# A change to a kernel

A Trainium2 kernel in raw Bass. Each change is traced through the code before it is run; then its result is given, and at the end why.

## The inputs

From the reference program:

~~~python
D_MODEL = 1024
BATCH = 1
SEQ = 512
DEPTH = 2
N_MIXERS = 2
D_FF = 2816
EPS = 1e-6
A_HEADS = 4
A_DK = 128
A_DV = 256
A_QK = A_HEADS * A_DK
A_V = A_HEADS * A_DV
A_CONV = 4
A_CHUNK = 64
A_PROJ = 2 * A_QK + 2 * A_V + 2 * A_HEADS
B_HEADS = 4
B_DH = 128
B_DV = 2 * B_DH
B_QK = B_HEADS * 2 * B_DH
B_V = B_HEADS * B_DV
B_PROJ = 2 * B_QK + B_V
ROPE_THETA = 500000.0
ROPE_DIM = B_DH // 4
Q_BLOCK = 128
N_A = (DEPTH + 1) // 2
N_B = DEPTH // 2
kernel_name = "hybrid_mlstm_diffattn_macaron_adaln"
_drawn_inputs = setup_inputs
def setup_inputs(seed: int = 0) -> dict:
    key = jax.random.key(seed)
    ks = jax.random.split(key, 24)
    f32 = jnp.float32
    def nrm(k, shape, scale):
        return jax.random.normal(k, shape, f32) * scale
    x = nrm(ks[0], (BATCH, SEQ, D_MODEL), 1.0)
    c = nrm(ks[1], (BATCH, D_MODEL), 1.0)
    offs = jax.random.randint(ks[2], (BATCH, 1), 0, 1024, dtype=jnp.int32)
    positions = (offs + jnp.arange(SEQ, dtype=jnp.int32)[None, :]).astype(jnp.int32)
    ada_w = nrm(ks[3], (DEPTH, D_MODEL, 9 * D_MODEL), 0.3 * D_MODEL ** -0.5)
    ada_base = jnp.zeros((DEPTH, 3, 3, D_MODEL), f32).at[:, :, 2, :].set(1.0)
    ada_b = (ada_base + nrm(ks[4], (DEPTH, 3, 3, D_MODEL), 0.02)).reshape(DEPTH, 9 * D_MODEL)
    norm_g = 1.0 + nrm(ks[5], (DEPTH, 3, D_MODEL), 0.02)
    ffn_w13 = nrm(ks[6], (DEPTH, 2, D_MODEL, 2 * D_FF), D_MODEL ** -0.5)
    ffn_w2 = nrm(ks[7], (DEPTH, 2, D_FF, D_MODEL), D_FF ** -0.5)
    a_w_in = nrm(ks[8], (N_A, D_MODEL, A_PROJ), D_MODEL ** -0.5)
    a_conv_w = nrm(ks[9], (N_A, A_CONV, 2 * A_QK), A_CONV ** -0.5)
    a_conv_b = nrm(ks[10], (N_A, 2 * A_QK), 0.02)
    i_bias = nrm(ks[11], (N_A, A_HEADS), 0.1)
    f_bias = jnp.linspace(3.0, 6.0, A_HEADS, dtype=f32)[None, :] + nrm(ks[12], (N_A, A_HEADS), 0.1)
    a_b_if = jnp.concatenate([i_bias, f_bias], axis=-1)
    a_norm_g = 1.0 + nrm(ks[13], (N_A, A_V), 0.02)
    a_w_out = nrm(ks[14], (N_A, A_V, D_MODEL), A_V ** -0.5)
    b_w_in = nrm(ks[15], (N_B, D_MODEL, B_PROJ), D_MODEL ** -0.5)
    b_lam = nrm(ks[16], (N_B, 4, B_DH), 0.1)
    b_norm_g = 1.0 + nrm(ks[17], (N_B, B_DV), 0.02)
    b_w_out = nrm(ks[18], (N_B, B_V, D_MODEL), B_V ** -0.5)
    final_g = 1.0 + nrm(ks[19], (D_MODEL,), 0.02)
    return {"x": x, "c": c, "positions": positions, "ada_w": ada_w, "ada_b": ada_b,
            "norm_g": norm_g, "ffn_w13": ffn_w13, "ffn_w2": ffn_w2,
            "a_w_in": a_w_in, "a_conv_w": a_conv_w, "a_conv_b": a_conv_b, "a_b_if": a_b_if,
            "a_norm_g": a_norm_g, "a_w_out": a_w_out,
            "b_w_in": b_w_in, "b_lam": b_lam, "b_norm_g": b_norm_g, "b_w_out": b_w_out,
            "final_g": final_g}
def setup_inputs(seed=0):
    import zlib
    import numpy as np
    out = dict(_drawn_inputs(seed))
    spreads = {}
    factors = {'a_conv_b': 8.0, 'a_norm_g': 12.773, 'b_norm_g': 23.937, 'final_g': 7.907}
    for name, (base, spread) in spreads.items():
        noise = np.random.default_rng([zlib.crc32(name.encode()), seed]).standard_normal(out[name].shape)
        drawn = base * np.exp(spread * noise) if base else spread * noise
        out[name] = __import__('jax').numpy.asarray(drawn.astype(out[name].dtype))
    for name, factor in factors.items():
        out[name] = (out[name] * factor).astype(out[name].dtype)
    return out
~~~

## The kernel

This version passes the check below. Parts that the changes do not touch are left out, as marked.

~~~python
import math
from contextlib import ExitStack
import numpy as np
import concourse.bass as bass
from concourse import mybir
F32 = mybir.dt.float32
F32R = mybir.dt.float32r
I32 = mybir.dt.int32
ALU = mybir.AluOpType
ACT = mybir.ActivationFunctionType
AX = mybir.AxisListType
P = 128
D = 1024
S = 512
FF = 2816
KT = D // P
FT = FF // P
ST = S // P
HEADS = 4
# ... lines 20 to 30 left out
SLOTS = 4
RAWS = 2
# ... lines 33 to 115 left out
def build_trunk(nc, x_rows, c_row, cols, gate_bias, rope_rows, positions, ada, w13, w2, wa, wb, out):
    ctx = ExitStack()
    with ctx:
# ... lines 119 to 129 left out
        h_hi = place("h_hi", [P, KT, S], F32R)
        h_lo = place("h_lo", [P, KT, S], F32R)
        arena_home = top[0]
        arena = place("arena", [P, 12, 512])
        raw = [arena[:, 2 * i:2 * i + 2, :].rearrange("p a s -> p (a s)") for i in range(2 * RAWS)]
        mod = at("mod", [P, KT, S], F32, arena_home + 8192)
        w_hi = [place(f"w_hi{i}", [P, 1024], F32R) for i in range(SLOTS)]
# ... lines 137 to 170 left out
        gbias = place("gbias", [HEADS, 2])
# ... lines 172 to 226 left out
        stats = ctx.enter_context(nc.psum_tensor("stats", [P, 2, S], F32))
        stat, aux = stats[:, 0, :], stats[:, 1, :]
        cond_bank = outp[:, :, :].rearrange("p a s -> p (a s)")
        raw_loaded = [sem(f"raw_loaded{i}") for i in range(2 * RAWS)]
        hi_ready = sem("hi_ready")
        lo_ready = sem("lo_ready")
        unit_done = sem("unit_done")
# ... lines 234 to 337 left out
        dve_step = sem("dve_step")
# ... lines 339 to 386 left out
        def _(sp):
            def load_unit(u, src, n=1024, after=None):
                base, more = u
                if 2 <= base < 4:
                    sp.dma_start(early_raw[base - 2][:, :], src).then_inc(early_raw_loaded[base - 2], 16)
                    return
                if base in (4, 5):
                    sp.wait_ge(lo_ready, base - 4 + 1)
                elif after is not None:
                    sp.wait_ge(lo_ready, after)
                elif base > 5:
                    sp.wait_ge(lo_ready, base + more - RAWS + 1)
                sp.dma_start(raw[base % RAWS][:, 0:n], src).then_inc(raw_loaded[base % RAWS], 16)
# ... lines 400 to 413 left out
            def ffn_fast(p):
# ... lines 415 to 422 left out
                def load_pair(j):
                    for part, buffer in enumerate(fast_raw(j)):
                        if j == 0:
                            sp.wait_ge(lo_ready, B - (B - 1 - buffer) % RAWS)
                        elif j == 1:
                            sp.wait_ge(t_lo_ready, 4 * (p + 1))
                        else:
                            sp.wait_ge(lo_ready, B + FAST_SLOTS * (j - 2) + 3)
# ... lines 431 to 456 left out
                sp.wait_ge(unit_done, W)
# ... lines 458 to 481 left out
            def spread_row(n, row, dst, ready, loaded):
# ... lines 483 to 485 left out
                sp.dma_start(dst[:, :, :], row_copy[n].unsqueeze(0).broadcast_to([P, HEADS, S])).then_inc(loaded, 16)
# ... lines 487 to 492 left out
            sp.wait_ge(av_done, HEADS)
# ... lines 494 to 507 left out
        def _(pool):
# ... lines 509 to 520 left out
            def first_low(u):
                pool.wait_ge(hi_ready, u + 1)
                src = raw[u] if u < 2 else early_raw[u - 2]
                pool.tensor_tensor(w_lo[u][:, :], src[:, :], w_hi[u][:, :].bitcast(F32), ALU.subtract)\
                    .then_inc(lo_ready, 1)
# ... lines 526 to 536 left out
            pool.wait_ge(lo_ready, 6)
# ... lines 538 to 543 left out
        def _(pe):
# ... lines 545 to 548 left out
            def block_of(s, n):
                return w_hi[s][:, n * P:(n + 1) * P], w_lo[s][:, n * P:(n + 1) * P]
# ... lines 551 to 553 left out
            def unit(base, more, bank):
                pe.wait_ge(lo_ready, base + more + 1)
                for k in range(KT):
                    last = three(bank, *block_of(base % SLOTS, k), h_hi[:, k, :], h_lo[:, k, :],
                                 k == 0, k == KT - 1)
                last.then_inc(unit_done, 1)
            def first_group(U, T, n):
                def product(s, k, half):
                    t = tok(half)
                    last = three(acc[:, s, t], *block_of((U + s) % SLOTS, k),
                                 h_hi[:, k, t], h_lo[:, k, t], k == 0, k == KT - 1)
                    if half == 1 and k == KT - 1:
                        last.then_inc(unit_done, 1)
                for half in range(2):
                    together = 3 if half else 2
                    side_by_side = KT - 2 if half else KT
                    for k in range(side_by_side):
                        pe.wait_ge(act_lo_ready, Q_IN[n] + 8 * half + k + 1)
                        for s in range(together):
                            if half == 0 and k == 0:
                                pe.wait_ge(lo_ready, U + s + 1)
# ... lines 575 to 580 left out
                    for s in range(together, 4):
                        if half == 0:
                            pe.wait_ge(lo_ready, U + s + 1)
# ... lines 584 to 588 left out
            def out_product(U, T, q, s, k, early=()):
                pe.wait_ge(act_lo_ready, q + k + 1)
                if k == 0:
                    pe.wait_ge(lo_ready, U + s + 1)
                    take_acc(T, s)
                y = early[k] if k < len(early) else (h_hi[:, k, :], h_lo[:, k, :])
                last = three(acc[:, s, :], *block_of((U + s) % SLOTS, k), *y, k == 0, k == KT - 1)
                if k == KT - 1:
                    last.then_inc(unit_done, 1)
# ... lines 598 to 603 left out
            def v_half(U, T, first):
                for m in range(4):
                    u = U + m
                    s = u % SLOTS
                    pe.wait_ge(lo_ready, u + 1)
# ... lines 609 to 615 left out
                    last.then_inc(unit_done, 1)
            def v_product(bank, tt, k, s):
                t, n = slice(tt * P, tt * P + P), k % 2 * 512
                return three(bank, h_hi[:, k, t], h_lo[:, k, t], w_hi[s][:, n:n + 512],
# ... lines 620 to 625 left out
            def opening_group():
                def product(s, k):
                    if k == 0:
                        pe.wait_ge(lo_ready, s + 1)
                        pe.wait_ge(x_kept_act, s + 1)
                    pe.wait_ge(act_lo_ready, k + 1)
                    last = three(acc[:, s, :], *block_of(s, k), h_hi[:, k, :], h_lo[:, k, :], k == 0, k == KT - 1)
                    if k == KT - 1:
                        last.then_inc(unit_done, 1)
# ... lines 635 to 655 left out
            def seven_products(p, j, more=0):
# ... lines 657 to 659 left out
                def lows(n):
                    pe.wait_ge(lo_ready, B + n + 1 + FAST_SLOTS * more)
                def term(bank, n, part, hi, lo, start):
                    s = (B + n) % SLOTS
                    for k in range(KT // 2):
                        c = slice(part * 512 + k * P, part * 512 + k * P + P)
                        last = three(bank, w_hi[s][:, c], w_lo[s][:, c], hi[:, k, :], lo[:, k, :],
                                     start and k == 0, k == KT // 2 - 1, onto=not start)
                    return last
                def block_of_h(rows, half):
                    k = slice(rows * KT // 2, (rows + 1) * KT // 2)
                    return h_hi[:, k, tok(half)], h_lo[:, k, tok(half)]
# ... lines 672 to 682 left out
                if j < 2:
                    for bank in (gate[:, 0, 0:H2], up[:, 0, 0:H2]):
                        pe.matmul(bank, w_hi[B % SLOTS][:, 0:P], h_hi[:, 0, 0:H2], start=True, stop=True)
                term(gate[:, 1, 0:H2], 0, 0, *block_of_h(0, 0), True).then_inc(tap_ready, 1)
                term(up[:, 1, 0:H2], 0, 1, *factor(T3, 2), True).then_inc(unit_done, 1)
# ... lines 688 to 690 left out
                term(gate[:, 0, 0:H2], 1, 0, *block_of_h(1, 0), False).then_inc(unit_done, 1)
# ... lines 692 to 694 left out
                term(up[:, 0, 0:H2], 2, 0, *factor(T4, 4), False).then_inc(unit_done, 1)
                lows(3)
                pe.wait_ge(tap_done, first + 3)
                term(gate[:, 1, 0:H2], 3, 0, *block_of_h(1, 1), False).then_inc(unit_done, 1)
            def ffn(p):
                U, T, W = U_FFN[p], T_FFN[p], W_FFN[p]
# ... lines 701 to 704 left out
                for i in range(PLAIN[p] // 2 - 1):
                    for k in range(4):
                        pe.wait_ge(acc_free[k], T[k] + 1 + i)
                        unit(U + 4 + k + 4 * i, 0, acc[:, k, :])
# ... lines 709 to 713 left out
                def out_tile(j, bank, t, use, more=0, hold=False, between=lambda m: None):
                    pe.wait_ge(out_free[bank], O_FFN[p][bank] + 1 + use + more)
                    for m in range(4):
                        base = W + 4 * j + m
                        pe.wait_ge(lo_ready, base + 1 + 8 * more)
                        pe.wait_ge(g_lo_ready, FT * p + W2_START[m] + W2_SPLIT[m])
                        for b in range(W2_SPLIT[m]):
                            kt = W2_START[m] + b
                            last = three(outp[:, bank, t], *block_of(base % SLOTS, b),
                                         g_hi[:, kt, t], g_lo[:, kt, t], kt == 0, kt == FT - 1)
                        if not hold:
                            last.then_inc(unit_done, 1)
# ... lines 726 to 734 left out
                n = N_FFN[p] + 1
                def norm_first_half(m):
                    if m == 0:
                        norm_sum(n, 0)
                out_tile(KT - 1, 0, tok(1), KT // 2, between=norm_first_half)
                if p == 3:
                    norm_sum(n, 1)
            def out_projection(U, T, O, n, early=()):
                for half in range(2):
                    t = tok(half)
                    for s in range(4, 8):
                        if half and s < 6:
                            pe.wait_ge(out_free[s - 4], O[s - 4] + 1)
                            bank = outp[:, s - 4, t]
                        else:
                            take_acc(T, s + 4 * half)
                            bank = acc[:, s % 4, t]
                        pe.wait_ge(lo_ready, U + s + 1)
                        for k in range(KT):
                            if half and s == 4 and k == 5:
                                norm_sum(n, 0)
                            y = [y[:, t] for y in early[k]] if k < len(early) else (h_hi[:, k, t], h_lo[:, k, t])
                            last = three(bank, *block_of((U + s) % SLOTS, k), *y, k == 0, k == KT - 1)
# ... lines 758 to 768 stand in the diff
                    last = pe.transpose(stat[:, 4 * j:4 * j + 4], rows[:, 2, j * P:(j + 1) * P],
                                        ident[0:HEADS, 0:HEADS])
                last.then_inc(u_turned, 1)
                v_half(U + 13, T, 12)
                def o_tile(t):
                    if t == 0:
                        pe.wait_ge(u_col_ready, 1)
                    else:
                        pe.wait_ge(a_o_ready, t)
                    unit(U + 17 + t, 0, stat[:, :])
                def scores(h):
                    for j in range(ST):
                        take_acc(T, 16 + 4 * h + j)
                        pe.matmul(acc[:, j, 0:S - j * P], a_qk[:, 4 + h, j * P:(j + 1) * P],
                                  a_qk[:, h, j * P:S], start=True, stop=True).then_inc(st_done, 1)
                def mix(h, between=()):
                    if h:
                        pe.wait_ge(den_read, h)
                    pe.wait_ge(weights_summed, h + 1)
                    pe.matmul(aux[:, 0:P], ones[:, :], a_wt[h % 2][:, 0:P], start=True, stop=True)
                    pe.matmul(aux[:, P:S], ones[:, :], a_ws[h % 2][:, :], start=True, stop=True)\
                      .then_inc(den_done, 1)
                    pe.wait_ge(out_free[0], O_A[0] + h + 1)
# ... lines 792 to 836 left out
                head_sum(2, aux)
# ... lines 838 to 849 left out
                def last_factor():
                    pe.wait_ge(a_factor_ready, 3)
                    spread_inverse(3, aux[:, :])
                out_first_group(U + 25, T_A_OUT, Q_A_OUT,
                                {(2, 2): lambda: spread_inverse(2, aux[:, :]), (3, 0): last_sum, (4, 0): last_factor},
                                first=2)
                out_projection(U + 25, T_A_OUT, O_A_OUT, 2, early)
            def mixer_b():
# ... lines 858 to 860 left out
                def chunk(c):
                    bank = acc[:, c % 2, :]
                    take_acc(T, 4 * (2 + c // 2) + c % 2)
                    if c < 12:
                        unit(U + 8 + c, 0, bank)
                        return
                    for k in range(KT):
                        u = U + 20 + k // 2
                        pe.wait_ge(lo_ready, u + 1)
                        last = v_product(bank, c - 12, k, u % SLOTS)
                        if c == 15 and k % 2:
                            last.then_inc(unit_done, 1)
# ... lines 873 to 917 left out
                def spread_inverse(h):
                    pe.wait_ge(b_inv_ready, h - 1)
                    pe.wait_ge(b_factor_ready, h)
                    pe.matmul(aux[:, :], ones[:, :], b_qk[:, 8 + 2 * h, :], start=True, stop=True)\
                      .then_inc(b_inv_spread, 1)
                chunk(0)
                for n in range(4 * HEADS):
# ... lines 925 to 927 left out
                    if n + 1 < 4 * HEADS:
# ... lines 929 to 949 left out
            pe.matmul(aux[:, 0:2], ones[:, :], lam_mul[:, :], start=True, stop=True).then_inc(lam_sum_done, 1)
# ... lines 951 to 964 left out
            pe.matmul(aux[:, :], ones[:, :], rstd[:, :], start=True, stop=True).then_inc(rstd_spread, 2)
# ... lines 966 to 972 left out
        def _(act):
            def high_part(base, more=0, n=1024):
# ... lines 975 to 978 left out
                else:
                    act.wait_ge(raw_loaded[base % RAWS], 16 * loads(base) + (16 // RAWS) * more)
                    act.wait_ge(unit_done, base + more - SLOTS + 1)
                src = early_raw[base - 2] if 2 <= base < 4 else raw[base % RAWS]
                act.activation(w_hi[base % SLOTS][:, 0:n], src[:, 0:n], ACT.Copy).then_inc(hi_ready, 1)
            def split_high(q, k, t=slice(0, S), bias=None, dst=None):
                act.wait_ge(src_ready, q + 1)
                if bias is None:
                    ins = act.activation(h_hi[:, k, t] if dst is None else dst, buf[k % 2][:, t], ACT.Copy)
                else:
                    ins = act.activation(h_hi[:, k, t], modulated_home(q, k)[:, t], ACT.Identity,
# ... lines 990 to 1016 left out
            def gate_of(p, f):
                u, j, F = U_FFN[p] + 2 * f, f % 2, FT * p + f
                act.wait_ge(unit_done, u + 1)
# ... lines 1020 to 1026 left out
            def fast_pairs(p):
# ... lines 1028 to 1040 left out
                def factor_high(j, n):
# ... lines 1042 to 1045 left out
                    act.wait_ge(unit_done, B + FAST_SLOTS * j + n - SLOTS + 1)
                    act.activation(slot(w_hi[(B + n) % SLOTS], n), two_factors(j, n), ACT.Copy).then_inc(hi_ready, 1)
# ... lines 1048 to 1052 left out
                def keep_shared(j):
                    act.wait_ge(unit_done, B + FAST_SLOTS * j + 1)
# ... lines 1055 to 1057 left out
                def fast_gate(j):
                    act.wait_ge(unit_done, B + FAST_SLOTS * (j + 1))
# ... lines 1060 to 1151 left out
            def mixer_a():
# ... lines 1153 to 1164 left out
                def o_gate(t):
                    act.wait_ge(unit_done, U + 17 + t + 1)
# ... lines 1167 to 1245 left out
            def mixer_b():
# ... lines 1247 to 1253 left out
                for t in range(4):
                    act.wait_ge(unit_done, U + t + 1)
# ... lines 1256 to 1258 left out
                def keep_chunk(c):
                    if c < 12:
                        act.wait_ge(unit_done, U + 8 + c + 1)
# ... lines 1262 to 1266 left out
                    else:
                        act.wait_ge(unit_done, U + 24)
# ... lines 1269 to 1301 left out
                def keep_factor(h):
                    act.wait_ge(b_inv_spread, h - 1)
                    act.activation(b_qk[:, 9 + 2 * h, :], aux[:, :], ACT.Copy).then_inc(b_factor_ready, 1)
                for n in range(4 * HEADS):
# ... lines 1306 to 1312 left out
                    if n == 14:
                        high_part(U + 24)
                        high_part(U + 25)
                        act.wait_ge(unit_done, U + 24)
# ... lines 1317 to 1337 left out
            act.dma_start(gbias[:, :], gate_bias).then_inc(small_loaded, 16)
# ... lines 1339 to 1405 left out
        def _(dve):
            chain = [0]
            def link(ins):
                chain[0] += 1
                ins.then_inc(dve_step, 1)
                dve.wait_ge(dve_step, chain[0])
            def colv(name, k, n=1):
                return col[:, COLS[name] + k:COLS[name] + k + n]
            def low_part(base, more=0, n=1024):
                dve.wait_ge(hi_ready, base + more + 1)
                s = base % SLOTS
                dve.tensor_tensor(w_lo[s][:, 0:n], raw[base % RAWS][:, 0:n],
                                  w_hi[s][:, 0:n].bitcast(F32), ALU.subtract).then_inc(lo_ready, 1)
            def lows(q, bias, make, t=slice(0, S)):
                def low(k):
                    dve.wait_ge(act_hi_ready, q + k + 1)
                    hi = h_hi[:, k, t].bitcast(F32)
                    if bias is None:
                        ins = dve.tensor_tensor(h_lo[:, k, t], buf[k % 2][:, t], hi, ALU.subtract)
                    else:
                        ins = dve.scalar_tensor_tensor(out=h_lo[:, k, t], in0=modulated_home(q, k)[:, t],
# ... lines 1427 to 1500 left out
            def add_square(r, i, t, more=0):
                dve.wait_ge(sq_done, SQ_BASE[r] + i + 1 + more)
                dve.wait_ge(sq_added, ADD_BASE[r] + i + 1 + more)
                dve.tensor_tensor(sumsq[:, t], sumsq[:, t], sq[:, t], ALU.add).then_inc(sq_added, 1)
            def ada_tile(src, by, total, done):
                dve.tensor_tensor_reduce(out=src, in0=src, in1=by, scale=1.0, scalar=0.0,
                                         op0=ALU.mult, op1=ALU.add, accum_out=total).then_inc(done, 1)
            def ada_bias(sl):
                dve.tensor_tensor(ada_v[:, sl, :], ada_sum[:, :], colv("ada_b", sl * KT, KT), ALU.add)\
# ... lines 1510 to 1523 left out
            def late_biases(p):
# ... lines 1525 to 1528 left out
                dve.tensor_tensor(ada_v[:, first:last, :], late_sum[:, 0:n, :],
                                  colv("ada_b", first * KT, n * KT).rearrange("p (a k) -> p a k", k=KT), ALU.add)\
                   .then_inc(ada_ready, n)
            def product(p, f):
                j, F = f % 2, FT * p + f
                dve.wait_ge(unit_done, U_FFN[p] + 2 * f + 2)
# ... lines 1535 to 1537 left out
            def product_low(p, f):
                dve.wait_ge(g_hi_ready, FT * p + f + 1)
                dve.tensor_tensor(g_lo[:, f, :], buf[f % 2][:, :], g_hi[:, f, :].bitcast(F32), ALU.subtract)\
                   .then_inc(g_lo_ready, 1)
            def fast_pairs(p):
                B, W, F, c = U_FAST[p], W_FFN[p], FAST_BEFORE[p], PLAIN[p] - 4
                U = U_FFN[p] + 2 * c
                def right_sum_of(i):
                    b11, b12, b22, b21 = (right_sum(t) for t in (T1, T3, T2, T4))
                    dst, one, other, op = ((b11, b11, b12, ALU.subtract), (b12, b22, b12, ALU.subtract),
                                           (b22, b22, b11, ALU.add), (b21, b22, b21, ALU.subtract))[i]
# ... lines 1549 to 1555 left out
                def right_low(i):
# ... lines 1557 to 1559 left out
                    if t == T2:
                        ins = dve.scalar_tensor_tensor(out=t_lo[t][:, :, :], in0=right_sum(t), scalar=-1.0, in1=hi,
                                                       op0=ALU.mult, op1=ALU.subtract)
                    else:
                        ins = dve.tensor_tensor(t_lo[t][:, :, :], right_sum(t), hi, ALU.subtract)
                    ins.then_inc(t_lo_ready, 1)
                def left_sum(j, n):
# ... lines 1567 to 1570 left out
                    if n == 0:
                        for part, buffer in enumerate((gate, up)):
                            count = loads(B + (B - buffer) % RAWS) if buffer < RAWS else HALF_BEFORE[p] + 1
                            count += j // 2
                            dve.wait_ge(raw_loaded[buffer], 16 * count)
                        if j:
                            dve.wait_ge(lo_ready, B + FAST_SLOTS * (j - 1) + 3)
                        else:
                            dve.wait_ge(t_lo_ready, 4 * (p + 1))
                        dve.tensor_tensor(arena[:, 8:10, :], arena[:, 2 * up + 1:2 * up + 3, :],
                                          arena[:, 2 * up:2 * up + 1, :].broadcast_to([P, 2, 512]), ALU.add)\
                           .then_inc(sums_ready, 1)
                    else:
                        dve.wait_ge(sums_ready, done + n)
                        if n == 2 and j:
                            dve.wait_ge(lo_ready, B + FAST_SLOTS * j)
                        a, b = ((8, 2 * gate), (10, 2 * gate + 1))[n - 1]
                        dve.tensor_tensor(arena[:, 9 + n, :], arena[:, a, :], arena[:, b, :], ALU.add)\
                           .then_inc(sums_ready, 1)
                def factor_low(j, n):
                    if j == FAST[p]:
                        low_part(W + n, 0, W2_SPLIT[n] * P)
                        return
                    dve.wait_ge(hi_ready, B + FAST_SLOTS * j + n + 1)
                    s = (B + n) % SLOTS
                    dve.tensor_tensor(slot(w_lo[s], n), two_factors(j, n), slot(w_hi[s], n).bitcast(F32), ALU.subtract)\
                       .then_inc(lo_ready, 1)
                def fast_product(j):
                    dve.wait_ge(unit_done, B + FAST_SLOTS * j + 3)
# ... lines 1600 to 1602 left out
                    dve.tensor_tensor(up[:, 0:4:3, :], up[:, 0:4:3, :],
                                      shared[j % 2][:, :].unsqueeze(1).broadcast_to([P, 2, H2]), ALU.add)\
# ... lines 1605 to 1609 left out
                low_part(U + 4)
                product(p, c)
                low_part(U + 5)
# ... lines 1613 to 1615 left out
                low_part(U + 6)
# ... lines 1617 to 1619 left out
                low_part(U + 7)
# ... lines 1621 to 1644 left out
                low_part(W + 2, 0, W2_SPLIT[2] * P)
                fast_product(FAST[p] - 1)
                product_low(p, FT - 1)
                low_part(W + 3, 0, W2_SPLIT[3] * P)
            def ffn(p):
# ... lines 1650 to 1652 left out
                for f in range(PLAIN[p] - 4):
                    u, tiles = U_FFN[p] + 2 * f, [(PLAIN_SLICES[f // 2], k) for k in range(KT)]
                    low_part(u + 4)
# ... lines 1656 to 1659 left out
                    low_part(u + 5)
# ... lines 1661 to 1663 left out
                dve.wait_ge(unit_done, W_FFN[p])
                dve.wait_ge(x_loaded, 16 * (p + 1))
                prepare_residual(r, 0.5)
                W = W_FFN[p]
                n2 = [w * P for w in W2_SPLIT]
                if p == 3:
                    with dve.Fori(0, KT // 2 - 1) as i:
                        for j in range(2):
                            for m in range(3):
                                low_part(W + 4 * (j + 1) + m, 8 * i, n2[m])
                            dve.wait_ge(unit_done, W + 4 * j + 4 + 8 * i)
                            residual(r, j, j, outp[:, j, :], out_free[j], more=2 * i, dyn=2 * i + j,
                                     unit=(W + 4 * (j + 1) + 3, 8 * i, n2[3]))
                else:
                    dve.wait_ge(cond_ready, 3 if p else 2)
                    for o in range(KT - 2):
                        for m in range(3):
                            low_part(W + 4 * (o + 1) + m, 0, n2[m])
                            for sl, k in late_tiles(p, o, m):
                                late_one(p, sl, k)
                        dve.wait_ge(unit_done, W + 4 * o + 4)
                        residual(r, o, o, outp[:, o % 2, :], out_free[o % 2], unit=(W + 4 * (o + 1) + 3, 0, n2[3]))
# ... lines 1686 to 1689 left out
                for m in range(3):
                    low_part(W + 4 * (KT - 1) + m, 0, n2[m])
# ... lines 1692 to 1696 left out
                dve.wait_ge(unit_done, W + 4 * (KT - 1))
                residual(r, KT - 2, KT - 2, outp[:, 0, :], out_free[0], unit=(W + 4 * (KT - 1) + 3, 0, n2[3]))
# ... lines 1699 to 1702 left out
                def update():
                    dve.wait_ge(unit_done, W + 4 * KT)
                    take_residual(KT - 1, outp[:, 0, tok(1)], out_free[0], tok(1))
                return update, lambda: add_square(r, KT, tok(1))
            def out_projection(U, r):
                prepare_residual(r, 1.0)
                for o in range(4):
                    dve.wait_ge(unit_done, U + o + 1)
                    residual(r, o, o, acc[:, o % 4, :], acc_free[o % 4], unit=(U + o + 4,))
                for o in range(4, KT):
                    dve.wait_ge(half_done, HALVES[r] + o - 4 + 1)
                    residual(r, o, o, acc[:, o % 4, tok(0)], acc_free[o % 4], tok(0))
                def update(o):
                    dve.wait_ge(unit_done, U + o + 1)
                    bank, free = (outp, out_free) if o < 6 else (acc, acc_free)
                    take_residual(o, bank[:, o % 4, tok(1)], free[o % 4], tok(1))
                return update, lambda o: add_square(r, o + 4, tok(1))
            def v_evac(U, dst, half, before):
                for m in range(3):
                    low_part(U + m + 4)
                for tt in range(2, 4):
                    if tt == 2:
                        dve.wait_ge(v_tile_done, before + 3)
                    else:
                        dve.wait_ge(unit_done, U + 4)
                    dve.tensor_copy(dst[:, tt, half * 512:half * 512 + 512], acc[:, tt, :])\
                       .then_inc(acc_free[tt], 1)
# ... lines 1730 to 1735 stand in the diff
                        dve.wait_ge(a_qk_ready, t - 1)
                    y, p = buf[t % 2], acc[:, t % 4, :]
                    tap = [colv("conv_w", TAPS * t + j) for j in range(TAPS)]
                    link(dve.tensor_scalar(y[:, :], p, tap[3], colv("conv_b", t), ALU.mult, ALU.add))
                    for back in range(1, TAPS):
                        ins = dve.scalar_tensor_tensor(out=y[:, back:S], in0=p[:, 0:S - back],
                                                       scalar=tap[3 - back], in1=y[:, back:S],
                                                       op0=ALU.mult, op1=ALU.add)
# ... lines 1744 to 1759 stand in the diff
                                         op0=ALU.mult, op1=ALU.min).then_inc(f_arg_ready, 1)
                low_part(U + 12)
                dve.wait_ge(dve_step, chain[0])
                dve.wait_ge(f_log_ready, 1)
                link(dve.tensor_tensor(R[7], R[4], R[6], ALU.subtract))
                link(dve.tensor_tensor_scan(R[1], rows_one[:, :], R[7], 0.0, ALU.mult, ALU.add))
                link(dve.tensor_tensor(R[2], R[0], R[1], ALU.subtract))
                link(dve.tensor_tensor_scan(R[3], R[2], R[2], 0.0, ALU.max, ALU.max))
                link(dve.tensor_scalar(R[4], R[3], -1.0, None, ALU.mult))
                dve.tensor_tensor(R[5], R[1], R[3], ALU.add).then_inc(m_rows_ready, 1)
                v_evac(U + 9, a_v, 0, 0)
                dve.wait_ge(u_turned, 1)
                dve.tensor_copy(u_col[:, :], stat[:, 0:ST * HEADS]).then_inc(u_col_ready, 1)
                def diagonal(h):
                    dve.wait_ge(neg_m_loaded, 16)
                    if h >= 2:
                        dve.wait_ge(decay_ready, h - 1)
                    dve.tensor_tensor(buf[h % 2][:, :].rearrange("p (j k) -> p j k", k=P),
                                      neg_m[:, h, :].rearrange("p (j k) -> p j k", k=P),
                                      mask_st[:, :].unsqueeze(1).broadcast_to([P, ST, P]), ALU.add)\
                       .then_inc(diag_ready, 1)
                def weights(h):
                    dve.wait_ge(decay_ready, h + 1)
# ... lines 1783 to 1788 left out
                    for j in range(1, ST):
# ... lines 1790 to 1794 left out
                        ins = dve.tensor_tensor(a_ws[h % 2][:, n:], w,
                                                a_wt[h % 2][:, WT_OFF[j]:WT_OFF[j] + S - j * P], ALU.add)
                        if j < ST - 1:
                            link(ins)
                    ins.then_inc(weights_summed, 1)
                def divisor(h):
                    dve.wait_ge(den_done, h + 1)
                    dve.wait_ge(exp_m_loaded, 16)
                    dve.scalar_tensor_tensor(out=rstd[:, :], in0=aux[:, :], scalar=-1.0, in1=exp_m[:, h, :],
                                             op0=ALU.mult, op1=ALU.max).then_inc(dve_step, 1)
                    chain[0] += 1
                    dve.wait_ge(dve_step, chain[0])
                    dve.tensor_tensor(rstd[:, :], aux[:, :], rstd[:, :], ALU.max).then_inc(den_read, 1)
                    dve.wait_ge(den_read, h + 1)
                    link(dve.reciprocal(sq[:, :], rstd[:, :]))
# ... lines 1810 to 1814 left out
                def gated(t):
                    dve.wait_ge(a_o_ready, t + 1)
                    dve.scalar_tensor_tensor(out=a_o[:, t, :], in0=a_o[:, t, :], scalar=1.0,
                                             in1=a_h[:, t, :], op0=ALU.add, op1=ALU.mult)\
                       .then_inc(gated_ready, 1)
                def pair(h):
                    dve.wait_ge(a_sq_ready, h + 1)
                    dve.tensor_tensor(a_qk[:, h, :], a_qk[:, h, :], a_qk[:, 4 + h, :], ALU.add)\
                       .then_inc(a_pair_ready, 1)
                def inverse(h):
                    cs = slice(ST * h, ST * h + ST)
                    dve.wait_ge(a_std_ready, h + 1)
                    link(dve.reciprocal(head_inv[:, cs], head_std[:, cs]))
# ... lines 1828 to 1831 left out
                link(dve.tensor_scalar(ag_col[:, :], colv("a_norm_g", 0, 8), 0.5, None, ALU.mult))
# ... lines 1833 to 1836 left out
                low_part(U + 21)
# ... lines 1838 to 1841 left out
                low_part(U + 22)
                diagonal(3)
                weights(2)
                low_part(U + 23)
                divisor(1)
                heads_out(1)
                low_part(U + 24)
                weights(3)
                low_part(U + 25)
# ... lines 1851 to 1856 left out
                low_part(U + 26)
# ... lines 1858 to 1862 left out
                low_part(U + 27)
# ... lines 1864 to 1872 left out
                def low(t):
                    lo, hi = (y_lo[t][:, :], y_hi[t][:, :]) if t < 2 else (h_lo[:, t, :], h_hi[:, t, :])
                    dve.wait_ge(act_hi_ready, Q_A_OUT + t + 1)
                    dve.tensor_tensor(lo, buf[t % 2][:, :], hi.bitcast(F32), ALU.subtract)\
# ... lines 1877 to 1885 left out
                low_part(U + 28)
# ... lines 1887 to 1904 left out
            def trig_angles():
                dve.wait_ge(pos_loaded, 16)
                link(dve.tensor_copy(trig_a[:, :], pos_i[:, :]))
                link(dve.tensor_scalar(trig_a[:, :], trig_a[:, :], rope_row[:, 0:1], None, ALU.mult))
            def trig_reduce(step):
                A, B = trig_a[:, :], trig_b[:, :]
                rounder = 1.5 * 2.0 ** 23
                link(dve.tensor_scalar(B, A, 1.0 / (step * TWO_PI), rounder, ALU.mult, ALU.add))
                link(dve.tensor_scalar(B, B, rounder, None, ALU.subtract))
                for part in two_pi_parts(step):
                    link(dve.scalar_tensor_tensor(out=A, in0=B, scalar=-part, in1=A,
                                                  op0=ALU.mult, op1=ALU.add))
            def trig_arguments():
                C, Sn, A, B = b_cos[:, :], b_sin[:, :], trig_a[:, :], trig_b[:, :]
                link(dve.tensor_scalar(A, A, math.pi * (1 - 2.0 ** -22), -math.pi * (1 - 2.0 ** -22),
                                       ALU.min, ALU.max))
                dve.tensor_scalar(Sn, A, rope_row[:, 1:2], None, ALU.mult).then_inc(trig_arg, 1)
                link(dve.scalar_tensor_tensor(out=B, in0=A, scalar=-1.0, in1=A, op0=ALU.mult, op1=ALU.min))
                dve.tensor_scalar(C, B, math.pi / 2, None, ALU.add).then_inc(trig_arg, 1)
            def mixer_b():
                U, T = U_B, T_B
                dve.wait_ge(lam_exp_ready, 1)
                link(dve.tensor_tensor(neg_lam[:, :], lam_exp[:, 1:2], lam_exp[:, 0:1], ALU.subtract))
                dve.tensor_scalar(neg_lam[:, :], neg_lam[:, :], LAM_INIT, None, ALU.subtract).then_inc(lam_ready, 1)
                dve.wait_ge(trig_ready, 2)
                dve.tensor_scalar(bg_col[:, :], colv("b_norm_g", 0, 2), 1.0 - LAM_INIT, None, ALU.mult)\
                   .then_inc(dve_step, 1)
                chain[0] += 1
                swap = [(n + HALF) % ROPE_DIM for n in range(ROPE_DIM)]
                def rope(t):
                    read_out(dve, T, t if t < 4 else 4 * (2 + (t - 4) // 2) + t % 2)
                    q = b_qk[0:ROPE_DIM, QK_TILE[t], :]
                    link(dve.stream_shuffle(b_rot[:, :], q, swap))
                    dve.tensor_tensor(b_tmp[:, :], q, b_cos[:, :], ALU.mult).then_inc(dve_step, 1)
                    chain[0] += 1
                    link(dve.tensor_tensor(b_rot[:, :], b_rot[:, :], b_sin[:, :], ALU.mult))
                    dve.tensor_tensor(q, b_tmp[:, :], b_rot[:, :], ALU.add).then_inc(rope_done, 1)
                    dve.wait_ge(rope_done, t + 1)
                def maxima(n):
# ... lines 1944 to 1946 left out
                    link(dve.tensor_tensor(diag, diag, mask_ts[:, :].unsqueeze(1).broadcast_to([P, 2, P]), ALU.add))
                    link(dve.tensor_reduce(row_max[:, n % 2, :], acc[:, 2:4, 0:(i + 1) * P], AX.X, ALU.max))
                    dve.tensor_scalar(neg_max[:, n % 2, :], row_max[:, n % 2, :], -1.0, None, ALU.mult)\
                       .then_inc(max_ready, 1)
                def combine(n):
# ... lines 1952 to 1956 left out
                    link(dve.reciprocal(inv, row_sum[:, n % 2, :]))
                    link(dve.tensor_tensor(inv[:, 1:2], inv[:, 1:2], neg_lam[:, :], ALU.mult))
                    link(dve.tensor_scalar(pr[:, 1, 0:N], pr[:, 1, 0:N], inv[:, 1:2], None, ALU.mult))
                    dve.scalar_tensor_tensor(out=pr[:, 0, 0:N], in0=pr[:, 0, 0:N], scalar=inv[:, 0:1],
                                             in1=pr[:, 1, 0:N], op0=ALU.mult, op1=ALU.add).then_inc(p_ready, 1)
                def keep(h):
                    dve.wait_ge(pv_done, h + 1)
                    dve.tensor_copy(b_o[:, 2 * h, :], head_bank(h, 0)).then_inc(dve_step, 1)
                    chain[0] += 1
                    dve.wait_ge(dve_step, chain[0])
                    dve.tensor_copy(b_o[:, 2 * h + 1, :], head_bank(h, 1)).then_inc(b_o_ready, 1)
                def pair(h):
                    dve.wait_ge(b_sq_ready, h + 1)
                    dve.tensor_tensor(b_qk[:, 2 * h, :], b_qk[:, 2 * h, :], b_qk[:, 2 * h + 1, :], ALU.add)\
                       .then_inc(b_pair_ready, 1)
                def inverse(h):
# ... lines 1973 to 1977 left out
                    link(dve.reciprocal(head_inv[:, cs], head_std[:, cs]))
# ... lines 1979 to 2052 left out
            dve.scalar_tensor_tensor(out=gate_col[:, :], in0=colv("ada_b", KT, KT), scalar=1.0,
                                     in1=colv("norm_g", 0, KT), op0=ALU.add, op1=ALU.mult).then_inc(early_bias, 1)
            dve.wait_ge(lam_sum_done, 1)
            dve.tensor_copy(lam_exp[:, :], aux[:, 0:2]).then_inc(lam_sum_kept, 1)
# ... lines 2057 to 2074 left out
            def first_modulated(k):
# ... lines 2076 to 2082 left out
                dve.scalar_tensor_tensor(out=stat[:, :], in0=x[:, k, :], scalar=scale_col[:, k:k + 1],
                                         in1=aux[:, :], op0=ALU.mult, op1=ALU.mult).then_inc(src_ready, 1)
# ... lines 2085 to 2109 left out
            update, add = ffn(3)
# ... lines 2111 to 2167 left out
~~~

## The check

Each version is built for the chip and then run in the instruction-level simulator with its race detector on. The run must end, and the outputs must be finite and agree with the reference within bounds. A version can fail by a data race, a semaphore race, a deadlock, NaN or inf, wrong values, a read of memory that it has not written, or a refusal by the build. The simulator fills memory that was never written with NaN and refuses most reads of bytes that still belong to an earlier tile.

## Change 1, to the kernel above

~~~diff
--- before.py
+++ after.py
@@ -758,11 +758,18 @@
                         last.then_inc(unit_done if half else half_done, 1)
             def mixer_a():
                 U, T = U_A, T_A
+                def gate_unit():
+                    pe.wait_ge(lo_ready, U + 9)
+                    for k in range(KT):
+                        both = block_of((U + 8) % SLOTS, k)[0]
+                        pe.matmul(aux[:, :], both, h_hi[:, k, :], start=k == 0, stop=False)
+                        last = pe.matmul(aux[:, :], both, h_lo[:, k, :], start=False, stop=k == KT - 1)
+                    last.then_inc(unit_done, 1)
                 first_group(U, T, 1)
                 for s in range(4, 8):
                     take_acc(T, s)
                     unit(U + s, 0, acc[:, s % 4, :])
-                unit(U + 8, 0, aux[:, :])
+                gate_unit()
                 v_half(U + 9, T, 8)
                 pe.wait_ge(m_rows_ready, 1)
                 for j in range(ST):
@@ -1730,6 +1737,12 @@
                 low_part(U + 7)
             def mixer_a():
                 U, T = U_A, T_A
+                def gate_low():
+                    dve.wait_ge(hi_ready, U + 9)
+                    both = w_hi[(U + 8) % SLOTS][:, :].rearrange("p (k c) -> p k c", c=P)
+                    src = raw[(U + 8) % RAWS].rearrange("p (k c) -> p k c", c=P)
+                    dve.tensor_tensor(both[:, :, 64:64 + 36], src[:, :, 0:36], both[:, :, 0:36].bitcast(F32),
+                                      ALU.subtract).then_inc(lo_ready, 1)
                 for t in range(8):
                     dve.wait_ge(unit_done, U + t + 1)
                     if t >= 2:
@@ -1744,16 +1757,25 @@
                         if back < TAPS - 1:
                             link(ins)
                     ins.then_inc(acc_free[t % 4], 1)
-                    low_part(U + t + 4)
+                    if t == 4:
+                        gate_low()
+                    else:
+                        low_part(U + t + 4)
                 link(dve.memset(rows_one[:, :], 1.0))
                 dve.wait_ge(unit_done, U + 9)
                 dve.wait_ge(small_loaded, 32)
                 R = [rows[:, n, :] for n in range(8)]
-                dve.tensor_scalar(R[0], aux[0:HEADS, :], gbias[:, 0:1], None, ALU.add).then_inc(dve_step, 1)
-                link(dve.tensor_copy(R[1], aux[32:32 + HEADS, :]))
+                dve.tensor_copy(R[1], aux[32:32 + HEADS, :]).then_inc(dve_step, 1)
+                dve.tensor_copy(R[2], aux[96:96 + HEADS, :]).then_inc(dve_step, 1)
+                dve.tensor_copy(R[0], aux[64:64 + HEADS, :]).then_inc(dve_step, 1)
+                chain[0] += 2
+                dve.wait_ge(dve_step, chain[0])
+                link(dve.scalar_tensor_tensor(out=R[2], in0=R[1], scalar=gbias[:, 1:2], in1=R[2],
+                                              op0=ALU.add, op1=ALU.add))
+                dve.wait_ge(dve_step, chain[0])
+                dve.scalar_tensor_tensor(out=R[0], in0=aux[0:HEADS, :], scalar=gbias[:, 0:1], in1=R[0],
+                                         op0=ALU.add, op1=ALU.add).then_inc(dve_step, 1)
                 chain[0] += 1
-                dve.wait_ge(dve_step, chain[0])
-                link(dve.tensor_scalar(R[2], R[1], gbias[:, 1:2], None, ALU.add))
                 dve.tensor_scalar(R[4], R[2], 0.0, None, ALU.min).then_inc(dve_step, 1)
                 chain[0] += 1
                 dve.scalar_tensor_tensor(out=R[3], in0=R[2], scalar=-1.0, in1=R[2],
~~~

### Trace

1. The diff, hunk by hunk.
 - PE, `mixer_a`: adds `gate_unit`, which replaces `unit(U + 8, 0, aux[:, :])`. It makes two matmuls per k into `aux`, reads only `w_hi` of the weights, and touches `lo_ready` and `unit_done`.
 - DVE, `mixer_a`: adds `gate_low`, which writes columns 64..99 of each 128-column block of `w_hi[(U + 8) % SLOTS]` from `raw`, and increments `lo_ready`.
 - DVE conv loop: at t == 4, `gate_low()` replaces `low_part(U + 8)`.
 - DVE gate rows: three copies from `aux` at partitions 32, 96 and 64 into R[1], R[2] and R[0], then two `scalar_tensor_tensor`. The `dve_step` count in `chain` is rewritten.

2. Are the bytes `gate_unit` reads written first? ACT's `high_part(U + 8)` fills `w_hi[s][:, 0:1024]` and increments `hi_ready`. `gate_low` starts with `dve.wait_ge(hi_ready, U + 9)`, the same threshold as `low_part(U + 8)`. PE waits `lo_ready >= U + 9`. The order is ACT full write, DVE partial write, PE read. The line `pe.wait_ge(lo_ready, U + 9)` closes it.

3. Does the in-place subtract overlap itself? With k = 0 it reads columns 0..35 and writes 64..99; with k = 7 it reads 896..931 and writes 960..995. The ranges are disjoint. Output and input both start at partition 0. The output is F32R and the input is `.bitcast(F32)`, the form `low_part` uses. Both operands have shape [128, 8, 36].

4. Can the slot be reused too early? The next user of the `w_hi` slot is unit U + 12, whose high part waits `unit_done >= U + 12 - 4 + 1 = U + 9`. `gate_unit` posts that value on its last matmul, and MATMULs complete in program order. The raw buffer is reloaded for U + 10 only after `lo_ready >= U + 9`, which `gate_low` posts after reading it. Both reuses are ordered, and the count stays at one `lo_ready` and one `unit_done` per unit.

5. Is the arithmetic right? The old evacuation took the input gate from rows 0..3 and the forget gate from rows 32..35. The packed low parts produce rows 64..67 and 96..99. The matmul passes both `h_hi` and `h_lo`, so rows 0 and 32 hold hi·(hi+lo), and rows 64 and 96 hold lo·(hi+lo). Their sum is the three-product result plus a tiny lo·lo term. The `start=k == 0` matmul clears the has_written bits over the one 2 KiB bank, and the other fifteen accumulate. Columns 36..63 and 100..127 only feed rows that nothing in the changed code reads. Values are fine if ordering holds.

6. Are the new DVE operands legal? Copies start at partitions 32, 64 and 96, all quadrant starts, and each has one PSUM input. `scalar_tensor_tensor` on R[2] has in0 R[1], in1 R[2] and scalar gbias, all from partition 0. The one on R[0] has a single PSUM tensor input, `aux[0:HEADS]`, with R[0] in SBUF. The limit of one PSUM tensor input is kept.

7. The `dve_step` count. Let b be `chain[0]` after `link(dve.memset(rows_one...))`, which increments once, counts once and waits for b.
 Old hunk: R[0] write gives b+1, and the R[1] copy gives b+2. `link` sets chain to b+1 and the next line to b+2, then the explicit wait is for b+2. `link` on R[2] posts b+3 and waits b+3. Three increments, three counts.

8. New hunk:
 - R[1] copy posts b+1, R[2] copy b+2, R[0] copy b+3.
 - `chain[0] += 2` sets b+2, and the wait is for b+2. R[1] and R[2] are complete.
 - `link(dve.scalar_tensor_tensor(out=R[2]...))` posts b+4, but chain becomes b+3, so its wait is for b+3. The R[0] copy alone meets that.
 - `dve.wait_ge(dve_step, chain[0])` is again b+3. It proves the R[0] copy, so the read of R[0] next is guarded.
 - The write of R[0] posts b+5, and the context line `chain[0] += 1` makes chain b+4.
 Five increments stand against four counts.

9. Does any later line restore the count before R[2] is read? The next instruction is `dve.tensor_scalar(R[4], R[2], 0.0, None, ALU.min)`. The last wait ahead of it is for b+3, while the write of R[2] it reads posts b+4. The removed `dve.wait_ge(dve_step, chain[0])` and `link(dve.tensor_scalar(R[2]...))` had supplied a wait on R[2] itself. So R[2] is written and then read with no semaphore between them.

10. Does the DVE queue order make it safe? The Trainium skill's Vector engine page states that the DRAIN between Vector instructions does not make a same-engine read-after-write safe without a semaphore. It measured that one intervening DVE op removes the stale read, and here the R[0] instruction does stand between. That is a timing observation rather than a semaphore ordering, so the access stays unordered for a race detector.

11. Is the deficit local? `chain` stays one behind for the rest of the DVE program, as far as the printed lines show. `dve.wait_ge(dve_step, chain[0])` before R[7] comes one short. Then `link(... R[7] ...)` waits for a value its predecessor already posted, and `tensor_tensor_scan(R[1], ..., R[7], ...)` reads R[7] directly behind its write. The same happens for R[1] to R[2], R[2] to R[3] and R[3] to R[4]. These have no intervening op, so even the measured relief is absent. Lines 1753 to 1759 are partly unseen (hunk 4's tail), but a balanced pair there keeps the deficit.

12. Could it hang instead? The semaphore runs ahead of `chain`, so every wait is satisfied early and none starves. All `dve_step` increments printed come from the one in-order DVE queue, so the wait thresholds are met by a fixed instruction. A semaphore race is less apt than a data race.

13. Weighing. Packing, slots, banks and legality hold. The certain fault is three counted-by-two copies: `chain[0] += 2` after three `then_inc`. It is met first where R[4] reads R[2], and again at each linked row operation. The forecast is a data race on `rows` in SBUF; wrong values could follow but would come after it.

Verdict before the run: it fails with a data race (chance of passing: 4 in 100).

### Result

The version failed with a data race.

~~~text
RaceCondition: Single-core race (core 0)
READ(rows_127) without proper synchronization with prior op WRITE(rows_127) which is DVE instruction #480, but this READ is only synchronized with DVE instructions through #479.
Prior Instruction I-12995 : DVE TensorScalarPtr wait:S[dve_step]>=29 out=[dt.float32@rows_127_set+1024:[[4096, 4], [1, 512]]] in=[dt.float32@rows_127_set+512:[[4096, 4], [1, 512]], dt.float32@gbias_93_set+1:[[2, 4], [1, 1]], dt.float32@rows_127_set+1024:[[4096, 4], [1, 512]]] op0=AluOpType.add reverse0=False op1=AluOpType.add reverse1=False apply_transpose=False is_tensor_scalar_addr=False is_scalar_tensor_tensor=True is_tensor_tensor_scan=False negate_second_output=False  update:S[dve_step]++1
Current Instruction I-12999 : DVE TensorScalarPtr out=[dt.float32@rows_127_set+2048:[[4096, 4], [1, 512]]] in=[dt.float32@rows_127_set+1024:[[4096, 4], [1, 512]], 0] op0=AluOpType.min reverse0=False op1=AluOpType.bypass reverse1=False apply_transpose=False is_tensor_scalar_addr=False is_scalar_tensor_tensor=False is_tensor_tensor_scan=False negate_second_output=False  update:S[dve_step]++1
~~~

## Trying a fix

Steps 8 and 9 found this. DVE #480, I-12995 with its wait for 29, writes R[2] at `rows_127_set+1024` and posts 30; its `link` waits only for 29. I-12999 reads R[2], synchronized through #479, the R[0] copy. The count after the three copies must rise by three.

~~~diff
--- before.py
+++ after.py
@@ -1769,5 +1769,5 @@
                 dve.tensor_copy(R[2], aux[96:96 + HEADS, :]).then_inc(dve_step, 1)
                 dve.tensor_copy(R[0], aux[64:64 + HEADS, :]).then_inc(dve_step, 1)
-                chain[0] += 2
+                chain[0] += 3
                 dve.wait_ge(dve_step, chain[0])
                 link(dve.scalar_tensor_tensor(out=R[2], in0=R[1], scalar=gbias[:, 1:2], in1=R[2],
~~~

From base 26 the copies post 27 to 29 and the wait is for 29. `link` on R[2] posts and waits for 30, the R[0] write posts 31, and the unchanged `chain[0] += 1` reaches 31. The later links regain their waits. No increment is missing, so nothing starves. The remaining risk is a fault in the packed `w_hi` columns or the unseen lines, which the race hid; the printed slot and bank orders look sound. Chance of passing: 88 in 100.

The patched version passed the check.

The run confirms `chain[0] += 3`; the patched version was not run on a chip. The 29 in the message is the wait ahead of the R[2] write, so the base is 27, not 26. "Posts 30", "waits only for 29" and the forecast's counts are each one too low. The patch cures the fault and keeps the whole change; R[2]'s sum now also waits for the R[0] copy. The second `dve.wait_ge(dve_step, chain[0])` is redundant, as it already was in change 1, since the `link` before it waits for the same count.

## Why change 1 failed

The rule is in the message and the Trainium skill's Vector engine page: queue order does not make a same-engine read-after-write safe. Before the change, `link` on R[2] waited for R[2]'s own increment.

On a chip, the reported pair has an intervening op, which removed the stale read in the cases the page measured. The scan's read of R[7] has neither a semaphore nor such an op. The page's stale cases were a `[P,1]` scalar operand and a tile's tail, not a whole row. Harm is possible; not run.

The trace in hindsight. Step 8 decided it: five increments against four counts. Step 9 named the reported pair, R[2] into R[4].

Step 11 is false in one sentence: "Lines 1753 to 1759 are partly unseen (hunk 4's tail)". The diff has only three hunks. The third ends at `dve.scalar_tensor_tensor(out=R[3], ...` and the printed kernel resumes at its `op0=ALU.mult, op1=ALU.min`, so nothing lies hidden between. The R[4] write there is visibly balanced (one increment, `chain[0] += 1`), so the deficit of one does reach R[7] and the scans.

The patched version differs only in the count, so it has neither the reported race nor the later short waits. Its pass also settles, for the simulator, the packing, in-place subtract and slot reuse of steps 2 to 6.

To carry over. When a change adds instructions that increment a semaphore whose wait value is a hand-kept counter, recount increments against counts through the hunk, and find which instruction meets each later wait. Until the count is restored, a shortfall of one lets each wait that is meant for the latest increment pass on the one before it.
